# A change to a kernel

A Trainium2 kernel in raw Bass. Each change is traced through the code before it is run; then its result is given, and at the end why.

## The inputs

From the reference program:

~~~python
D_MODEL = 1024
BATCH = 1
SEQ = 512
DEPTH = 2
N_META = 16
POOL_WIDTH = D_MODEL // 2
POOL_WINDOWS = (2, 4, 8, 16)
POOL_GROUPS = len(POOL_WINDOWS)
POOL_GROUP_DIM = POOL_WIDTH // POOL_GROUPS
N_HEADS = 8
QK_NOPE_DIM = 64
QK_ROPE_DIM = 32
QK_HEAD_DIM = QK_NOPE_DIM + QK_ROPE_DIM
V_HEAD_DIM = 64
MLA_WIDTH = N_HEADS * V_HEAD_DIM
KV_LORA_RANK = 256
Q_LORA_RANK = 768
ROPE_THETA = 10000.0
NORM_EPS = 1e-6
Q_BLOCK = 128
MASK_VALUE = -1e30
IN_SPLITS = (POOL_WIDTH, POOL_WIDTH, Q_LORA_RANK, KV_LORA_RANK, QK_ROPE_DIM, MLA_WIDTH, D_MODEL, D_MODEL)
D_IN = sum(IN_SPLITS)
IN_SPLIT_POINTS = tuple(int(v) for v in np.cumsum(IN_SPLITS)[:-1])
DEPTH_2 = 1
N_ATTN_HEADS = 8
SUB_HEAD_DIM = 64
V_HEAD_DIM_2 = 2 * SUB_HEAD_DIM
ATTN_WIDTH = N_ATTN_HEADS * V_HEAD_DIM_2
LAMBDA_BASE = 0.8
LAMBDA_AMP = 0.6
LAMBDA_RATE = 0.3
LRU_WIDTH = 1024
LRU_BLOCKS = 8
LRU_BLOCK_DIM = LRU_WIDTH // LRU_BLOCKS
CONV_WIDTH = 4
CONV_PAD_LEFT = (CONV_WIDTH - 1) // 2
LRU_C = 8.0
def setup_inputs(seed=0):
    out = dict(first_inputs(seed))
    for name, value in second_inputs(seed + 1).items():
        if name != "x":
            out[name + "_2"] = value
    return out
def setup_inputs(seed=0):
    import zlib
    import numpy as np
    out = dict(_drawn_inputs(seed))
    spreads = {}
    factors = {'norm_gain': 3.384,
     'pool_scale': 7.432,
     'q_a_norm_gain': 8.0,
     'kv_a_norm_gain': 8.0,
     'q_norm_gain': 8.0,
     'k_norm_gain': 8.0,
     'b_gates_2': 47.126,
     'q_norm_gain_2': 24.272,
     'k_norm_gain_2': 12.934,
     'attn_subln_gain_2': 109.695,
     'lru_ba_2': 200.0,
     'lru_bi_2': 200.0,
     'norm2_gain_2': 9.779,
     'b_group_router_2': 34.634,
     'b_expert_router_2': 44.8,
     'norm1_gain_2': 3.254,
     'lambda_q1_2': 6.163,
     'lambda_k1_2': 5.797,
     'lambda_k2_2': 5.626,
     'conv_w_2': 27.728,
     'conv_b_2': 64.0,
     'lru_wa_2': 45.512,
     'lru_wi_2': 43.408,
     'lru_lambda_2': 41.824,
     'w_lru_o_2': 8.0}
    for name, (base, spread) in spreads.items():
        noise = np.random.default_rng([zlib.crc32(name.encode()), seed]).standard_normal(out[name].shape)
        drawn = base * np.exp(spread * noise) if base else spread * noise
        out[name] = __import__('jax').numpy.asarray(drawn.astype(out[name].dtype))
    for name, factor in factors.items():
        out[name] = (out[name] * factor).astype(out[name].dtype)
    return out
~~~

## The kernel

This version passes the check below. Parts that the changes do not touch are left out, as marked.

~~~python
import math
from contextlib import ExitStack
import numpy as np
import concourse.bass as bass
from concourse import mybir
from concourse.alu_op_type import AluOpType as ALU
F32 = mybir.dt.float32
I32 = mybir.dt.int32
F32R = mybir.dt.float32r
U32 = mybir.dt.uint32
ACT = mybir.ActivationFunctionType
AX = mybir.AxisListType
P = 128
D = 1024
DC = D // P
SEQ = 512
META = 16
T = META + SEQ
HALF = T // 2
LAYERS = 2
HEADS = 8
NOPE, ROPE, VD = 64, 32, 64
QK = NOPE + ROPE
# ... lines 24 to 26 left out
PG = POOLW // P
# ... lines 28 to 31 left out
PAD = 16
LV = 22
C_U, C_Z, C_Q, C_ROPE, C_ZM, C_GP, C_GM = 0, 512, 1024, 2048, 2080, 2592, 3616
# ... lines 35 to 42 left out
ACCS = 4
# ... lines 44 to 46 left out
K_LT = K_TIE + 16
K_IOTA = K_LT + P
K_TOKEN = K_IOTA + P
# ... lines 50 to 58 left out
SUB = 64
# ... lines 60 to 99 left out
    inv = (10000.0 ** (-(np.arange(0, SUB, 2, dtype=np.float32) / np.float32(SUB)).astype(np.float64)))
# ... lines 101 to 104 left out
class Counts:
# ... lines 106 to 110 left out
        self.layer, self.before = None, {}
    def mark(self, sem, label=None, by=1):
        if self.layer == 0:
            self.before.setdefault(sem.name, self.value.get(sem.name, 0))
        self.value[sem.name] = self.value.get(sem.name, 0) + by
        if label is not None:
            assert (sem.name, label, self.layer) not in self.marks, label
            self.marks[sem.name, label, self.layer] = (self.inside and self.inside[0], self.value[sem.name])
# ... lines 119 to 137 left out
    def at(self, sem, label, back=0):
        if self.known is None:
            return 1
        marks = self.known.marks
        if self.layer is not None and back and self.layer == 0:
            return self.known.before[sem.name]
        if self.layer is not None and (sem.name, label, self.layer) in marks:
            return marks[sem.name, label, self.layer - back][1]
        key = (sem.name, label, None)
        loop, v = marks[key if key in marks else (sem.name, label, LAYERS - 1)]
        return self._value(sem.name, loop, v, back)
# ... lines 149 to 157 left out
def program(nc, a, out, known=None, debug=None):
    n = Counts(known)
    mark, at, now = n.mark, n.at, n.now
    with ExitStack() as ctx:
# ... lines 162 to 171 left out
        hres, hres_split = sb_split("hres", [P, DC, T])
        h, h_split = sb_split("h", [P, DC, T])
        upad, upad_split = sb_split("upad", [P, PG, PAD + T])
        zp, zp_split = sb_split("zp", [P, PG, T])
        latent, latent_split = sb_split("latent", [P, QC + KC, T])
        krope, krope_split = sb_split("krope", [P, 2, T])
        qk, qk_split = sb_split("qk", [P, 2 * HEADS, T])
        v, v_split = sb_split("v", [P, NT, HEADS * VD])
        work, work_split = sb_split("work", [P, DC, T])
        gate = sb("gate", [P, 2, T])
# ... lines 182 to 186 left out
        lv = sb("lv", [P, LV])
# ... lines 188 to 202 left out
        inv = sb("inv", [P, T])
# ... lines 204 to 227 left out
        zp_up = [upad_split[:, g, PAD:] for g in range(PG)]
        zp_low = [zp_split[:, g, :] for g in range(PG)]
        o_up = [qk_split[:, c, :] for c in range(PG)]
        o_low = [o_split[:, c, :] for c in range(PG)]
        m_up = [zp_split[:, c, :] if c < PG else upad_split[:, c - PG, PAD:] for c in range(DC)]
        m_low = [work_split[:, c, :] for c in range(DC)]
# ... lines 234 to 308 left out
        acc = ctx.enter_context(nc.psum_tensor("acc", [P, ACCS, 2, 512], F32))
# ... lines 310 to 312 left out
        act_made = sem("act_made")
        dve_made = sem("dve_made")
        pool_made = sem("pool_made")
# ... lines 316 to 349 left out
        def layer_granules(layer):
# ... lines 351 to 353 left out
            gp, gm = cut("gp", w, C_GP, 256, 4), cut("gm", w, C_GM, 256, 4)
            pup, mup = cut("pup", a["pool_w_up"][layer], 0, 512, 2), cut("mup", a["mla_w_up"][layer], 0, 512, 2)
# ... lines 356 to 386 left out
        COLS2 = {f"{x}{i}": 1024 * j + WIDE * i
                 for j, x in enumerate(("q", "k", "v", "lx", "lg", "ga", "gl")) for i in range(4)}
# ... lines 389 to 401 left out
        for over in ("+",):
            shapes1["gate" + over], shapes1["up" + over] = (0, DC, HID), (1, DC, HID)
            shapes1["down" + over] = (2, HID // P, D)
        background = ([("z", i) for i in range(PG)] + [("pg", i) for i in range(PG)]
# ... lines 406 to 411 stand in the diff
        def gate_uses():
            order = []
            for x in background:
                if x[0] in ("z", "gp"):
                    order.append(x)
            order += [("zm", c) for c in range(PG)] + [("gm", m) for m in range(DC)]
            return {x: i for i, x in enumerate(order)}, order
        gate_no, gate_order = gate_uses()
        def gate_reader(x):
            return {"z": ("zs", x[1]), "gp": ("yp", x[1]), "zm": ("og", x[1]), "gm": ("mg", x[1])}[x[0]]
# ... lines 422 to 434 left out
        JOBS_A = ([(("c", j), f"cq{j // 2}", j % 2) for j in range(QC + KC)]
                  + [(("u", j), f"u{j // 2}", j % 2) for j in range(PG)] + [(("rope", 0), "rope", 0)])
        JOBS_B = ([(("z", j), f"z{j // 2}", j % 2) for j in range(PG)]
                  + [x for m in range(DC) for x in ((("gp", m), f"gp{m // 2}", m % 2), (("yp", m), f"pup{m // 4}", m % 4))])
        JOBS_C = ([(("zm", j), f"zm{j // 2}", j % 2) for j in range(PG)]
# ... lines 440 to 497 left out
        def _(sp):
# ... lines 499 to 501 left out
            sp.wait_ge(pool_made, at(pool_made, "vrows"))
# ... lines 503 to 511 left out
            def load_granule(i, name, src):
                slot = PLACE1[i]
                before = [x for x, place in zip(LAST1[:i], PLACE1) if place == slot]
                if before or n.layer:
                    last = before[-1] if before else [x for x, place in zip(LAST1, PLACE1) if place == slot][-1]
                    sp.wait_ge(psum_filled, at(psum_filled, spent_in(last), back=not before))
# ... lines 518 to 577 left out
            for name in GRANULES2:
# ... lines 579 to 581 left out
                else:
                    last = [x for x, place in zip(LAST1, PLACE1) if place == slot][-1]
                    sp.wait_ge(psum_filled, at(psum_filled, spent_in(last)))
# ... lines 585 to 634 left out
            if debug is not None:
                sp.wait_ge(dve_evacuated, at(dve_evacuated, ("out2", DC - 1)))
                sp.dma_start(debug, hres[:, :, :]).then_inc(stored, 16)
                sp.wait_ge(stored, 16 * QT + 16)
        @block.tensor
        def _(pe):
# ... lines 641 to 659 left out
            def drained():
                last = {x[1].name: x for users in jobs[-ACCS:] for x in users}
                for x in last.values():
# ... lines 663 to 665 left out
                slot = shapes1[name][0]
                pe.wait_ge(w1_loaded[slot], at(w1_loaded[slot], name))
            def product(label, reader, lhs, rhs, rows_=P, at_row=0, before=None):
                dst = accumulator(label, reader)
# ... lines 670 to 675 stand in the diff
                                               start=(k == 0), stop=(k == len(lhs) - 1),
                                               skip_group_check=True)
                done(ins, label)
            def product_split(label, reader, up, low, before=None):
# ... lines 680 to 682 left out
                by = pool_made if jobs_ is JOBS_B else dve_made
                pe.wait_ge(by, at(by, ("wlow",) + label))
                w1, w0 = weight_up(jobs_, j), columns(name, column, ring_split)
                last, rows_ = w1.shape[1] - 1, w1.shape[2]
# ... lines 687 to 692 stand in the diff
                            ins = nc.tensor.matmul(dst[0:rows_, half, 0:HALF], w[:, k, :], x[:, c],
                                                   start=(k == 0 and i == 0), stop=(k == last and i == 2),
                                                   skip_group_check=True)
                done(ins, label)
            def first_products():
                dst = [accumulator(("c", c), act_evacuated) for c in range(2)]
                for k in range(DC):
                    pe.wait_ge(dve_made, at(dve_made, ("hlow", k)))
                    for c in range(2):
                        if k == 0:
                            pe.wait_ge(dve_made, at(dve_made, ("wlow", "c", c)))
                        w1, w0 = weight_up(JOBS_A, c), columns("cq0", c, ring_split)
                        for half in range(2):
                            t = slice(half * HALF, (half + 1) * HALF)
                            for i, (w, x) in enumerate(((w1, h_up[k]), (w1, h_low[k]), (w0, h_up[k]))):
                                ins = nc.tensor.matmul(dst[c][:, half, 0:HALF], w[:, k, :], x[:, t],
                                                       start=(k == 0 and i == 0), stop=(k == DC - 1 and i == 2),
                                                       skip_group_check=True)
# ... lines 711 to 715 left out
            pe.wait_ge(pool_made, at(pool_made, "ones"))
            pe.wait_ge(dve_made, at(dve_made, "blank"))
            dst = accumulator("vecs", dve_evacuated)
            keep_busy(dst[:, 1, :], 7, work[:, 0, 0:512])
# ... lines 720 to 745 left out
            pe.wait_ge(pool_made, at(pool_made, "ones"))
            for n.layer in range(LAYERS):
# ... lines 748 to 760 left out
                for j in range(PG):
                    product_split(("u", j), dve_evacuated, h_up, h_low)
                    if j == 0:
                        pe.wait_ge(pool_made, at(pool_made, "ckv_sum"))
# ... lines 765 to 767 left out
                def unit(j):
# ... lines 769 to 774 left out
                    for k in range(count):
# ... lines 776 to 778 left out
                        if kind == "q":
                            if begins and k % 2 == 0:
                                pe.wait_ge(pool_made, at(pool_made, ("wlow", "qb", k // 2)))
                            w1 = q_up[k // 2][:, k % 2 * 2 * width:(k % 2 + 1) * 2 * width]
                            w0 = weight(f"qb{k // 2}", ring_split)[:, k % 2, :]
                        else:
                            w1, w0 = kv_up[:, k * D:(k + 1) * D], weight("kvb", ring_split)[:, k, :]
                        up, low = cn_up[first + k][:, t0:t0 + nt], cn_low[first + k][:, t0:t0 + nt]
                        for half in range(2):
                            c = slice(half * width, (half + 1) * width)
                            for part, (x, w) in enumerate(((up, w1), (low, w1), (up, w0))):
                                ins = nc.tensor.matmul(dst[0:nt, half, 0:width], x, w[:, c],
                                                       start=(k == 0 and part == 0), stop=(k == count - 1 and part == 2),
                                                       skip_group_check=True)
# ... lines 793 to 836 left out
                def values(pair):
                    hd, i = items[2 * pair]
                    nt = TILES[i][1]
                    pe.wait_ge(act_evacuated, at(act_evacuated, ("t", 2 * pair + 1)))
                    dst = accumulator(("o", pair), act_evacuated)
                    for j in range(i + 1):
                        nk = TILES[j][1]
                        for c in range(2):
                            ins = nc.tensor.matmul(dst[VD * c:VD * c + VD, 0, 0:nt],
                                                   v[0:nk, j, (hd + c) * VD:(hd + c + 1) * VD],
                                                   probsT[c][0:nk, j, 0:nt], start=(j == 0), stop=(j == i),
                                                   skip_group_check=True)
                    done(ins, ("o", pair))
                def back(x):
# ... lines 851 to 853 left out
                    elif kind == "pg":
                        if m == 0:
                            loaded("pg")
                        pe.wait_ge(dve_made, at(dve_made, ("mixed", m)))
                        product(x, dve_evacuated, [weight("pg")[:, m, :]], lambda k: upad[:, m, PAD:])
                    elif kind == "gp":
                        product_split(x, dve_evacuated, h_up, h_low)
                    else:
                        product_split(x, dve_evacuated, zp_up, zp_low,
                                      before=(lambda k: pe.wait_ge(pool_made, at(pool_made, ("zplow", k))))
                                      if m == 0 else None)
                for s in range(STEPS):
                    if s < len(items):
                        scores(s)
                    for x in background_at(s, STEPS):
# ... lines 869 to 878 stand in the diff
                    product_split(("gm", m), dve_evacuated, h_up, h_low)
                    product_split(("ym", m), dve_evacuated, o_up, o_low,
                                  before=(lambda k: pe.wait_ge(dve_made, at(dve_made, ("olow", k))))
                                  if m == 0 else None)
                for m in range(DC):
                    product_split(("out", m), dve_evacuated, m_up, m_low,
                                  before=(lambda k: pe.wait_ge(dve_made, at(dve_made, ("mlow", k))))
                                  if m == 0 else None)
            n.layer = None
            def product2(label, reader, lhs, rhs, before=None):
                dst = accumulator(label, reader)
                for k, w in enumerate(lhs):
                    if before:
                        before(k)
                    ins = nc.tensor.matmul(dst[:, 0, :], w, rhs(k), start=(k == 0), stop=(k == len(lhs) - 1))
                done(ins, label)
            def product3(label, reader, up, low, before=None):
# ... lines 896 to 898 left out
                by = pool_made if i in LOW_BY_POOL else dve_made
                pe.wait_ge(by, at(by, ("wlow",) + label))
                w1, w0 = weight2_up(i), columns2(name, j, ring_split)
                for k in range(DC):
                    if before:
                        before(k)
                    for i, (w, x) in enumerate(((w1, up[k]), (w1, low[k]), (w0, up[k]))):
# ... lines 906 to 912 left out
            def wide_pair(label, reader, name, i, pair, before=None):
# ... lines 914 to 917 left out
                w1, w0 = wide_up(i), weight2(name, ring_split)
                for side in range(2):
                    rows_ = slice((2 * pair + side) * P, (2 * pair + side + 1) * P)
# ... lines 921 to 968 left out
            def lx_passes(step):
                for x in range(passes_to[step], passes_to[step + 1]):
# ... lines 971 to 977 left out
                    w1, w0 = weight2_up(i), columns2(f"lx{c // 2}", c % 2, ring_split)
                    w, moved = ((w1, h2_up), (w1, h2_low), (w0, h2_up))[part]
                    ins = nc.tensor.matmul(lx_at[-1], w[:, k, :], moved[k], start=x == 0, stop=x == LX_PASSES - 1,
                                           skip_group_check=True)
# ... lines 982 to 1024 left out
            def lru(u):
# ... lines 1026 to 1029 left out
                if d == 0:
                    pe.wait_ge(pool_made, at(pool_made, ("conv", c)))
# ... lines 1032 to 1095 left out
            for i in range(QT):
                for j in range(i + 1):
                    lhs = late(K_LT, P) if j == i else ones[:, :]
# ... lines 1099 to 1243 left out
        def _(act):
# ... lines 1245 to 1248 left out
            def flat2(x):
                return x.rearrange("p (a t) -> p a t", a=2)
            for i in range(4):
                act.dma_start(xin[:, i, :], a["x"][0, i * P:(i + 1) * P, :]).then_inc(x_loaded, 16)
            act.dma_start(metain[0:META, :], a["meta_tokens"]).then_inc(x_loaded, 16)
            act.wait_ge(dve_made, at(dve_made, "angles"))
            nc.scalar.activation(sinT, krope[NOPE:QK, 0, :], ACT.Sin).then_inc(act_made, 1)
# ... lines 1256 to 1259 left out
            def squares(c, of, label):
                by = act_evacuated if of in [("x", i) for i in X_BY_ACT] else dve_evacuated
                act.wait_ge(by, at(by, of))
                nc.scalar.activation(latent[:, c, :], hres[:, c, :], ACT.Square).then_inc(squared, 1)
                mark(squared, label)
            def upper(dst, src, label):
                nc.scalar.activation(dst, src, ACT.Copy).then_inc(act_made, 1)
                mark(act_made, label)
            def weights_upper(jobs_, i):
                if i < len(jobs_):
# ... lines 1270 to 1278 left out
                    elif jobs_ is JOBS_A:
                        if n.layer:
                            act.wait_ge(psum_filled, at(psum_filled, ("ym" if i < 2 else "out", DC - 1), back=1))
# ... lines 1282 to 1288 left out
            def weights2_upper(i):
                if i < len(JOBS_2):
# ... lines 1291 to 1293 left out
                    if i < 4:
                        act.wait_ge(psum_filled, at(psum_filled, ("ym" if i < 2 else "out", DC - 1)))
# ... lines 1296 to 1302 left out
            def h_upper(c, of):
# ... lines 1304 to 1306 left out
                nc.scalar.activation(h_up[c], hres[:, c, :], ACT.Copy, scale=vecs[:, g:g + 1]).then_inc(act_made, 1)
# ... lines 1308 to 1327 left out
            for n.layer in range(LAYERS):
# ... lines 1329 to 1337 left out
                for c in range(QC + KC):
# ... lines 1339 to 1342 left out
                    nc.scalar.activation(flat2(latent[:, c, :]), src, ACT.Copy).then_inc(act_evacuated, 1)
# ... lines 1344 to 1385 left out
                def unit_root(j):
# ... lines 1387 to 1390 left out
                    nc.scalar.activation(x, x, ACT.Sqrt, scale=1.0 / QK, bias=small[0:nt, 1:2]).then_inc(act_made, 1)
                    mark(act_made, ("root", kind, i))
                def unit_turned(j):
# ... lines 1394 to 1399 left out
                    nc.scalar.activation((qT if kind == "q" else kT)[0:QK, :, t0:t0 + nt], src, ACT.Copy,
                                         scale=small[0:QK, g:g + 1]).then_inc(act_evacuated, 1)
# ... lines 1402 to 1412 left out
                def gate_free(x):
                    i = gate_no[x]
                    if i >= 2:
                        y = gate_reader(gate_order[i - 2])
                        s_ = dve_evacuated if y[0] in ("z", "yp") else dve_made
                        act.wait_ge(s_, at(s_, y))
                    return gate[:, i % 2, :]
# ... lines 1420 to 1426 stand in the diff
                    if s < len(items):
                        hd, i = items[s]
                        t0, nt = TILES[i]
# ... lines 1430 to 1434 left out
                        nc.scalar.activation(
                            probs[s % 3][0:nt, 0:t0 + nt],
                            acc[0:nt, slot, :, :].rearrange("p a b -> p (a b)")[:, 0:t0 + nt],
                            ACT.Exp, scale=SCALE1, bias=small[0:nt, 2 + s % 3:3 + s % 3],
# ... lines 1439 to 1453 left out
                    if 2 <= s < len(items) + 2:
# ... lines 1455 to 1461 left out
                        ins = nc.scalar.activation(probsT[s % 2][0:META, 0, 0:nt], src[0:META, 0, 0:nt], ACT.Copy)
                        if i:
                            ins = nc.scalar.activation(probsT[s % 2][:, 1:i + 1, 0:nt], src[:, 1:i + 1, 0:nt], ACT.Copy)
                        ins.then_inc(act_evacuated, 1)
                        mark(act_evacuated, ("t", s - 2))
# ... lines 1467 to 1473 stand in the diff
                        weights_upper(JOBS_C, 2 * (s - STEPS + 3))
# ... lines 1475 to 1492 stand in the diff
                    if m:
                        merged_upper(m - 1)
                    weights_upper(JOBS_C, job_no["ym", m][1] + 4)
# ... lines 1496 to 1498 left out
                for m in range(DC):
                    weights_upper(JOBS_C, job_no["out", m][1] + 4)
                    if here + 1 < LAYERS:
# ... lines 1502 to 1505 left out
                    else:
                        act.wait_ge(dve_evacuated, at(dve_evacuated, ("out", m)))
                        n.layer = None
                        nc.scalar.activation(h2_up[m], xr[:, m, :], ACT.Copy, scale=vec2[:, V_N1 + m:V_N1 + m + 1])\
# ... lines 1510 to 1513 left out
                    if m in (4, 5) and here + 1 < LAYERS:
# ... lines 1515 to 1525 left out
            def evacuated(ins, label):
                ins.then_inc(act_evacuated, 1)
                mark(act_evacuated, label)
            def made(ins, label):
                ins.then_inc(act_made, 1)
                mark(act_made, label)
# ... lines 1532 to 1623 left out
            for c in range(DC + LAG):
# ... lines 1625 to 1627 left out
                if c >= LAG:
# ... lines 1629 to 1631 left out
                    elif i == 0:
                        act.wait_ge(pool_made, at(pool_made, ("conv", DC - 1)))
# ... lines 1634 to 1637 left out
            for c in range(DC):
                act.wait_ge(pool_made, at(pool_made, ("lgs", c)))
# ... lines 1640 to 1812 left out
            act.sem_inc(all_stored, 1)
        @block.vector
        def _(dve):
# ... lines 1816 to 1824 stand in the diff
                dve.wait_ge(dve_step, now(dve_step))
            def made(ins, label):
                ins.then_inc(dve_made, 1)
                mark(dve_made, label)
            def evacuated(ins, label):
                ins.then_inc(dve_evacuated, 1)
                mark(dve_evacuated, label)
            stt, ts = nc.vector.scalar_tensor_tensor, nc.vector.tensor_scalar
            made(nc.vector.memset(work[:, 0, 0:512], 0.0), "blank")
# ... lines 1834 to 1839 left out
            nc.vector.tensor_copy(ang[:, 0:META], const[NOPE:QK, K_META:K_META + META])
            chain(nc.vector.tensor_copy(ang[:, META:T], krope[NOPE:QK, 0, META:T].bitcast(I32)))
            chain(ts(ang[:, META:T], ang[:, META:T], float(META), None, ALU.add))
# ... lines 1843 to 1860 left out
            def lower(dst, src, up, label, of):
                dve.wait_ge(act_made, at(act_made, of))
                made(nc.vector.tensor_tensor(dst, src, up.bitcast(F32), ALU.subtract), label)
# ... lines 1864 to 1911 left out
            for n.layer in range(LAYERS):
# ... lines 1913 to 1975 left out
                def mixed(g):
                    w = 2 ** (g + 1)
                    dve.wait_ge(pool_made, at(pool_made, ("window", g)))
# ... lines 1979 to 1997 left out
                def unit_normed(j):
# ... lines 1999 to 2006 left out
                    if kind == "q":
                        src = acc[0:nt, slot, :, 0:HEADS * QK // 2].rearrange("p a (h c) -> p a h c", c=QK)
                        inv = x.rearrange("p (a h) -> p a h", a=2).unsqueeze(3).to_broadcast([nt, 2, HEADS // 2, QK])
# ... lines 2010 to 2017 left out
                    else:
                        src = acc[0:nt, slot, :, :].rearrange("p a (h c) -> p a h c", h=HEADS // 2)[:, :, :, 0:NOPE]
                        inv = x.rearrange("p (a h) -> p a h", a=2).unsqueeze(3).to_broadcast([nt, 2, HEADS // 2, NOPE])
                        evacuated(nc.vector.tensor_tensor(y.rearrange("p (a h) c -> p a h c", a=2)[:, :, :, 0:NOPE], src, inv,
# ... lines 2022 to 2025 left out
                for j in range(UNITS):
                    unit_sums(j)
                    unit_normed(j)
                    if j == 0:
                        lower(weight("kvb", ring_split), weight("kvb"), kv_up.rearrange("p (k m) -> p k m", k=KC),
# ... lines 2031 to 2034 left out
                def gate_free(x):
                    i = gate_no[x]
                    if i >= 2:
                        y = gate_reader(gate_order[i - 2])
                        s_ = dve_evacuated if y[0] == "yp" else dve_made
                        dve.wait_ge(s_, at(s_, y))
# ... lines 2041 to 2067 stand in the diff
                    t0, nt = TILES[i]
                    r = small[0:nt, 5 + s % 3:6 + s % 3]
                    dve.wait_ge(act_evacuated, at(act_evacuated, ("s", s)))
                    chain(nc.vector.reciprocal(r, r))
# ... lines 2072 to 2086 left out
                        normalise(s - 1)
                    for x in background_at(s, STEPS):
                        back(x)
                for i in range(4):
# ... lines 2091 to 2120 stand in the diff
                        merged_lower(m - 1)
# ... lines 2122 to 2137 stand in the diff
                        if m:
                            dve.wait_ge(dve_evacuated, at(dve_evacuated, ("out", m - 1)))
                        n.layer = here + 1
                        if m:
# ... lines 2142 to 2150 left out
                    if m in (4, 5) and here + 1 == LAYERS:
# ... lines 2152 to 2155 left out
                if here + 1 < LAYERS:
# ... lines 2157 to 2408 left out
            tokens = spread(late(K_TOKEN, 4), 16)
# ... lines 2410 to 2424 left out
            def weights_low(j):
                i, half = divmod(j, 2)
                dve.wait_ge(w_up_made, j + 1)
                nc.vector.tensor_tensor(granule_half(i, half, "low"), granule_half(i, half, "raw"),
                                        granule_half(i, half, "up").bitcast(F32), ALU.subtract).then_inc(w_low_made, 1)
# ... lines 2430 to 2544 left out
        def _(pool):
            nc.gpsimd.memset(vrows2, 0.0).then_inc(pool_step, 1)
            mark(pool_step)
            nc.gpsimd.memset(vrows, 0.0).then_inc(pool_made, 1)
            mark(pool_made, "vrows")
            nc.gpsimd.memset(ones[:, :], 1.0).then_inc(pool_made, 1)
            mark(pool_made, "ones")
            def chain(ins):
                ins.then_inc(pool_step, 1)
                mark(pool_step)
                pool.wait_ge(pool_step, now(pool_step))
# ... lines 2556 to 2571 left out
            def low_part(dst, src, up, of, label):
                pool.wait_ge(act_made, at(act_made, of))
                nc.gpsimd.tensor_tensor(dst, src, up.bitcast(F32), ALU.subtract).then_inc(pool_made, 1)
                mark(pool_made, label)
# ... lines 2576 to 2579 left out
            for n.layer in range(LAYERS):
                pool.wait_ge(square_sum, at(square_sum, "sum", back=1))
                for c in range(1, QC + KC):
# ... lines 2583 to 2594 left out
                    else:
                        ins.then_inc(pool_made, 1)
                        mark(pool_made, "ckv_sum")
                def heads_low(j):
                    low_part(weight(f"qb{j}", ring_split).rearrange("p k m -> p (k m)"),
                             weight(f"qb{j}").rearrange("p k m -> p (k m)"), q_up[j], ("wup", "qb", j), ("wlow", "qb", j))
                heads_low(0)
                for g in range(PG):
# ... lines 2603 to 2612 left out
                    for j, dst in enumerate(order):
# ... lines 2614 to 2617 left out
                        ins = nc.gpsimd.tensor_tensor(dst[:, lo:], src[:, lo:], src[:, lo - sh:PAD + T - sh], ALU.add)
                        src = dst
                        if j < g:
                            chain(ins)
                    ins.then_inc(pool_made, 1)
# ... lines 2623 to 2634 stand in the diff
                label, name, j = JOBS_2[i]
                pool.wait_ge(act_made, at(act_made, ("wup",) + label))
                nc.gpsimd.tensor_tensor(columns2(name, j, ring_split), columns2(name, j), weight2_up(i).bitcast(F32),
                                        ALU.subtract).then_inc(pool_made, 1)
                mark(pool_made, ("wlow",) + label)
            for c in range(DC):
# ... lines 2641 to 2644 left out
                else:
                    pool.wait_ge(pool_made, at(pool_made, ("conv", c - 1)))
# ... lines 2647 to 2656 left out
                nc.gpsimd.tensor_tensor(lru_x[:, c, 0:S], y, z, ALU.add).then_inc(pool_made, 1)
                mark(pool_made, ("conv", c))
            for c in range(DC):
                pool.wait_ge(act_evacuated, at(act_evacuated, ("lg", c)))
                nc.gpsimd.tensor_tensor(gelu[c], gelu[c], inv2, ALU.mult).then_inc(pool_made, 1)
# ... lines 2662 to 2717 left out
~~~

## The check

Each version is built for the chip and then run in the instruction-level simulator with its race detector on. The run must end, and the outputs must be finite and agree with the reference within bounds. A version can fail by a data race, a semaphore race, a deadlock, NaN or inf, wrong values, a read of memory that it has not written, or a refusal by the build. The simulator fills memory that was never written with NaN and refuses most reads of bytes that still belong to an earlier tile.

## Change 1, to the kernel above

~~~diff
--- before.py
+++ after.py
@@ -406,6 +406,11 @@
                       + [x for m in range(DC) for x in (("gp", m), ("yp", m))])
         items_of = [[(2 * pair + j, i) for pair in range(HEADS // 2) for i in tiles_of(l) for j in range(2)]
                     for l in range(LAYERS)]
+        LAST_ONLY = ("z", "pg", "gp", "yp", "zm", "gm", "ym", "out")
+        def without_meta(label):
+            return n.layer == LAYERS - 1 and label[0] in LAST_ONLY
+        def kept(x):
+            return x[:, META:] if n.layer == LAYERS - 1 else x
         def background_at(step, steps):
             lo, hi = -(-step * len(background) // steps), -(-(step + 1) * len(background) // steps)
             return background[lo:hi]
@@ -670,6 +675,10 @@
                 for k, w in enumerate(lhs):
                     if before:
                         before(k)
+                    if without_meta(label):
+                        ins = nc.tensor.matmul(dst[at_row:at_row + rows_, 0, :], w, rhs(k)[:, META:],
+                                               start=(k == 0), stop=(k == len(lhs) - 1), skip_group_check=True)
+                        continue
                     for half in range(2):
                         ins = nc.tensor.matmul(dst[at_row:at_row + rows_, half, 0:HALF], w,
                                                rhs(k)[:, half * HALF:(half + 1) * HALF],
@@ -687,6 +696,12 @@
                 for k in range(last + 1):
                     if before:
                         before(k)
+                    if without_meta(label):
+                        for i, (w, x) in enumerate(((w1, up[k]), (w1, low[k]), (w0, up[k]))):
+                            ins = nc.tensor.matmul(dst[0:rows_, 0, :], w[:, k, :], x[:, META:T],
+                                                   start=(k == 0 and i == 0), stop=(k == last and i == 2),
+                                                   skip_group_check=True)
+                        continue
                     for half in range(2):
                         c = slice(half * HALF, (half + 1) * HALF)
                         for i, (w, x) in enumerate(((w1, up[k]), (w1, low[k]), (w0, up[k]))):
@@ -869,10 +884,10 @@
                         back(x)
                     if s < BEHIND:
                         unit_turn(UNITS - BEHIND + s)
+                    if s >= 4 and s % 2 == 0:
+                        values(s // 2 - 2)
                     if 2 <= s < len(items) + 2:
                         turn(s - 2)
-                    if s >= 4 and s % 2 == 0:
-                        values(s // 2 - 2)
                 for c in range(PG):
                     product_split(("zm", c), dve_evacuated, h_up, h_low)
                 for m in range(DC):
@@ -1420,7 +1435,8 @@
                 def back(x):
                     if x[0] in ("z", "gp"):
                         act.wait_ge(dve_evacuated, at(dve_evacuated, x))
-                        src, dst = (zp[:, x[1], :], gate_free(x)) if x[0] == "z" else (gate[:, gate_no[x] % 2, :],) * 2
+                        src, dst = (kept(zp[:, x[1], :]), kept(gate_free(x))) if x[0] == "z" else \
+                            (kept(gate[:, gate_no[x] % 2, :]),) * 2
                         nc.scalar.activation(dst, src, ACT.Tanh, scale=0.5).then_inc(act_made, 1)
                         mark(act_made, ("tanh",) + x)
                 for s in range(STEPS):
@@ -1467,7 +1483,7 @@
                     for x in background_at(s, STEPS):
                         if x[0] == "pg":
                             act.wait_ge(dve_evacuated, at(dve_evacuated, x))
-                            upper(zp_up[x[1]], zp[:, x[1], :], ("zpup", x[1]))
+                            upper(kept(zp_up[x[1]]), kept(zp[:, x[1], :]), ("zpup", x[1]))
                         else:
                             weights_upper(JOBS_B, job_no[x][1] + 2)
                     if s in (STEPS - 3, STEPS - 2):
@@ -1475,18 +1491,18 @@
                         weights_upper(JOBS_C, 2 * (s - STEPS + 3) + 1)
                 for c in range(PG):
                     act.wait_ge(dve_evacuated, at(dve_evacuated, ("zm", c)))
-                    nc.scalar.activation(gate_free(("zm", c)), krope[:, c % 2, :], ACT.Tanh, scale=0.5).then_inc(act_made, 1)
+                    nc.scalar.activation(kept(gate_free(("zm", c))), kept(krope[:, c % 2, :]), ACT.Tanh, scale=0.5).then_inc(act_made, 1)
                     mark(act_made, ("tanh", "zm", c))
                     weights_upper(JOBS_C, c + 4)
                 for c in range(PG):
                     act.wait_ge(dve_made, at(dve_made, ("og", c)))
-                    upper(o_up[c], o[:, c, :], ("oup", c))
+                    upper(kept(o_up[c]), kept(o[:, c, :]), ("oup", c))
                 def merged_upper(m):
                     act.wait_ge(dve_made, at(dve_made, ("mg", m)))
-                    upper(m_up[m], work[:, m, :], ("mup", m))
+                    upper(kept(m_up[m]), kept(work[:, m, :]), ("mup", m))
                 for m in range(DC):
                     act.wait_ge(dve_evacuated, at(dve_evacuated, ("gm", m)))
-                    g = gate[:, gate_no["gm", m] % 2, :]
+                    g = kept(gate[:, gate_no["gm", m] % 2, :])
                     nc.scalar.activation(g, g, ACT.Tanh, scale=0.5).then_inc(act_made, 1)
                     mark(act_made, ("tanh", "gm", m))
                     weights_upper(JOBS_C, job_no["gm", m][1] + 4)
@@ -1816,9 +1832,11 @@
             def result(label):
                 dve.wait_ge(psum_filled, at(psum_filled, label))
                 slot = n.slot((label))
-                return acc[:, slot, :, 0:HALF]
+                return acc[:, slot, 0, :] if without_meta(label) else acc[:, slot, :, 0:HALF]
             def flat2(x):
                 return x.rearrange("p (a t) -> p a t", a=2)
+            def tokens(x):
+                return x[:, META:T] if n.layer == LAYERS - 1 else flat2(x)
             def chain(ins):
                 ins.then_inc(dve_step, 1)
                 mark(dve_step)
@@ -2041,27 +2059,27 @@
                     return gate[:, i % 2, :]
                 def z_gated(m):
                     dve.wait_ge(act_made, at(act_made, ("tanh", "z", m)))
-                    made(stt(out=zp[:, m, :], in0=gate[:, gate_no["z", m] % 2, :], scalar=1.0, in1=zp[:, m, :],
+                    made(stt(out=kept(zp[:, m, :]), in0=kept(gate[:, gate_no["z", m] % 2, :]), scalar=1.0, in1=kept(zp[:, m, :]),
                              op0=ALU.add, op1=ALU.mult), ("zs", m))
                 def back(x):
                     kind, m = x
                     src = result(x)
                     if kind == "z":
-                        evacuated(nc.vector.tensor_tensor(flat2(zp[:, m, :]), src, flat2(inv[:, :]), ALU.mult), x)
+                        evacuated(nc.vector.tensor_tensor(tokens(zp[:, m, :]), src, tokens(inv[:, :]), ALU.mult), x)
                         if m:
                             z_gated(m - 1)
                     elif kind == "pg":
                         if m == 0:
                             z_gated(PG - 1)
                         dve.wait_ge(dve_made, at(dve_made, ("zs", m)))
-                        evacuated(stt(out=flat2(zp[:, m, :]), in0=src, scalar=lv[:, 16 + m:17 + m],
-                                      in1=flat2(zp[:, m, :]), op0=ALU.mult, op1=ALU.mult), x)
+                        evacuated(stt(out=tokens(zp[:, m, :]), in0=src, scalar=lv[:, 16 + m:17 + m],
+                                      in1=tokens(zp[:, m, :]), op0=ALU.mult, op1=ALU.mult), x)
                     elif kind == "gp":
-                        evacuated(nc.vector.tensor_tensor(flat2(gate_free(x)), src, flat2(inv[:, :]), ALU.mult), x)
+                        evacuated(nc.vector.tensor_tensor(tokens(gate_free(x)), src, tokens(inv[:, :]), ALU.mult), x)
                     elif kind == "yp":
                         dve.wait_ge(act_made, at(act_made, ("tanh", "gp", m)))
                         g = gate[:, gate_no["gp", m] % 2, :]
-                        evacuated(stt(out=flat2(work[:, m, :]), in0=flat2(g), scalar=1.0, in1=src,
+                        evacuated(stt(out=tokens(work[:, m, :]), in0=tokens(g), scalar=1.0, in1=src,
                                       op0=ALU.add, op1=ALU.mult), x)
                 def normalise(s):
                     hd, i = items[s]
@@ -2091,30 +2109,28 @@
                     weights_lower(JOBS_C, i)
                 def out_gated(c):
                     dve.wait_ge(act_made, at(act_made, ("tanh", "zm", c)))
-                    g = gate[:, gate_no["zm", c] % 2, :]
-                    chain(stt(out=g, in0=g, scalar=1.0, in1=krope[:, c % 2, :], op0=ALU.add, op1=ALU.mult))
+                    g = kept(gate[:, gate_no["zm", c] % 2, :])
+                    chain(stt(out=g, in0=g, scalar=1.0, in1=kept(krope[:, c % 2, :]), op0=ALU.add, op1=ALU.mult))
                     if c == 0:
                         dve.wait_ge(act_evacuated, at(act_evacuated, ("o", len(items) // 2 - 1)))
-                        if n.layer == LAYERS - 1:
-                            dve.wait_ge(pool_made, at(pool_made, "no_meta"))
-                    made(nc.vector.tensor_tensor(o[:, c, :], o[:, c, :], g, ALU.mult), ("og", c))
+                    made(nc.vector.tensor_tensor(kept(o[:, c, :]), kept(o[:, c, :]), g, ALU.mult), ("og", c))
                 for c in range(PG):
                     src = result(("zm", c))
                     if c >= 2:
                         dve.wait_ge(dve_made, at(dve_made, ("og", c - 2)))
-                    evacuated(nc.vector.tensor_tensor(flat2(krope[:, c % 2, :]), src, flat2(inv[:, :]), ALU.mult),
+                    evacuated(nc.vector.tensor_tensor(tokens(krope[:, c % 2, :]), src, tokens(inv[:, :]), ALU.mult),
                               ("zm", c))
                     if c:
                         out_gated(c - 1)
                     weights_lower(JOBS_C, c + 4)
                 out_gated(PG - 1)
                 for c in range(PG):
-                    lower(o_low[c], o[:, c, :], o_up[c], ("olow", c), ("oup", c))
+                    lower(kept(o_low[c]), kept(o[:, c, :]), kept(o_up[c]), ("olow", c), ("oup", c))
                 def merged_lower(m):
-                    lower(m_low[m], work[:, m, :], m_up[m], ("mlow", m), ("mup", m))
+                    lower(kept(m_low[m]), kept(work[:, m, :]), kept(m_up[m]), ("mlow", m), ("mup", m))
                 for m in range(DC):
                     src = result(("gm", m))
-                    evacuated(nc.vector.tensor_tensor(flat2(gate_free(("gm", m))), src, flat2(inv[:, :]), ALU.mult),
+                    evacuated(nc.vector.tensor_tensor(tokens(gate_free(("gm", m))), src, tokens(inv[:, :]), ALU.mult),
                               ("gm", m))
                     weights_lower(JOBS_C, job_no["gm", m][1] + 4)
                     if m:
@@ -2122,16 +2138,16 @@
                     src = result(("ym", m))
                     dve.wait_ge(act_made, at(act_made, ("tanh", "gm", m)))
                     g = gate[:, gate_no["gm", m] % 2, :]
-                    evacuated(stt(out=flat2(g), in0=flat2(g), scalar=1.0, in1=src, op0=ALU.add, op1=ALU.mult),
+                    evacuated(stt(out=tokens(g), in0=tokens(g), scalar=1.0, in1=src, op0=ALU.add, op1=ALU.mult),
                               ("ym", m))
                     dve.wait_ge(dve_evacuated, at(dve_evacuated, ("ym", m)))
-                    made(nc.vector.tensor_tensor(work[:, m, :], work[:, m, :], g, ALU.add), ("mg", m))
+                    made(nc.vector.tensor_tensor(kept(work[:, m, :]), kept(work[:, m, :]), kept(g), ALU.add), ("mg", m))
                     weights_lower(JOBS_C, job_no["ym", m][1] + 4)
                 merged_lower(DC - 1)
                 here = n.layer
                 for m in range(DC):
                     src = result(("out", m))
-                    evacuated(stt(out=flat2(hres[:, m, :]), in0=src, scalar=0.25, in1=flat2(hres[:, m, :]),
+                    evacuated(stt(out=tokens(hres[:, m, :]), in0=src, scalar=0.25, in1=tokens(hres[:, m, :]),
                                   op0=ALU.mult, op1=ALU.add), ("out", m))
                     weights_lower(JOBS_C, job_no["out", m][1] + 4)
                     if here + 1 < LAYERS:
@@ -2623,12 +2639,9 @@
                     mark(pool_made, ("window", g))
                 for i in range(len(JOBS_B)):
                     weights_low_part(JOBS_B, i)
-                    if i == 1 and n.layer == LAYERS - 1:
-                        nc.gpsimd.memset(o[:, :, 0:META], 0.0).then_inc(pool_made, 1)
-                        mark(pool_made, "no_meta")
                     if JOBS_B[i][0] == ("yp", 0):
                         for g in range(PG):
-                            low_part(zp_low[g], zp[:, g, :], zp_up[g], ("zpup", g), ("zplow", g))
+                            low_part(kept(zp_low[g]), kept(zp[:, g, :]), kept(zp_up[g]), ("zpup", g), ("zplow", g))
                 sum_squares("sq", "sum")
             n.layer = None
             def weights2_lower(i):
~~~

### Trace

1. The diff, hunk by hunk.
- New helpers `without_meta(label)` (last layer, kinds in `LAST_ONLY`) and `kept(x)` (`x[:, META:]` on layer 1).
- `product`: one matmul per k into `dst[.., 0, :]`, moving operand `rhs(k)[:, META:]`.
- `product_split`: three matmuls per k into `dst[0:rows_, 0, :]`, moving operand `x[:, META:T]`.
- PE step loop: `values(s // 2 - 2)` now comes before `turn(s - 2)`. This touches `probsT`, the accumulator order, `psum_filled` and `act_evacuated`.
- ACT hunks: Tanh and `upper` operands on `zp`, `gate`, `krope`, `o`, `work` and their `_up` views wrapped in `kept`.
- DVE `result` returns `acc[:, slot, 0, :]`, and `tokens` is new.
- DVE hunks: `flat2` becomes `tokens`, plain operands become `kept`, and the wait on `"no_meta"` is removed.
- Pool: the memset of `o[:, :, 0:META]` and its `pool_made` increment are removed, and the `low_part` operands are wrapped in `kept`.

2. Matmul shapes. T = 528 and META = 16, so `META:T` is 512 columns. `acc` is `[P, 4, 2, 512]` fp32, so `dst[:, 0, :]` is 512 × 4 = 2048 bytes. The Trainium skill, "PSUM — Partial Sum Buffer", allows one bank of 512 fp32 per matmul, which this fills exactly. For `pg`, `upad[:, m, PAD:]` has 528 columns and `[:, META:]` leaves 512. `zp_up` and `m_up` are also 528 wide, and `16:528` lies inside them. The offset is 64 bytes, a multiple of the element size. `start` is set at k = 0, i = 0 only, and one group occupies the bank.

3. Does `done(ins, label)` still get the last matmul? The `continue` skips only the `half` loop, so `ins` holds the final matmul of the last k. One increment per label remains.

4. Do writer and reader agree on the layout? PE and DVE call the same `without_meta`. All eight kinds are read by DVE through `result`: z, pg, gp, yp in `back`, then zm, gm, ym, out. Each is paired with `tokens(...)`, which is `[128, 512]` on layer 1 and `[128, 2, 264]` on layer 0. Kind `u` is not in `LAST_ONLY` and keeps both halves. Each instruction takes one PSUM input, on DVE.

5. `n.layer` inside the DVE `out` loop. That loop sets `n.layer = here + 1` under `if here + 1 < LAYERS`. If it stayed 1 for m = 1 of layer 0, `result` and `tokens` would take the short form. The existing `at(psum_filled, ("out", m))` in `result` also keys on `n.layer`: with layer 1 it would name the next layer's product, which PE makes only after this evacuation. The later test `here + 1 == LAYERS` is in the same loop. The restoring line is in lines 2142 to 2150, which are left out. On ACT, the code after `n.layer = None` uses no `kept`.

6. The name `tokens`. Line 2409 of the DVE body has `tokens = spread(late(K_TOKEN, 4), 16)`. The `def tokens` runs at the top of the body, the layer loop uses it, and the reassignment comes after that loop. Every call sees the function.

7. The removed memset. Its only wait was `dve.wait_ge(pool_made, at(pool_made, "no_meta"))`, removed with it. The increment and its `mark` go together, so later `pool_made` values drop by one on both sides. The layer-1 readers of `o` are `out_gated`, `upper(o_up)` and `lower(o_low)`, and all now read columns 16 to 527. The `ym` matmuls read `o_up` and `o_low` at `META:T`. No printed reader of columns 0 to 15 remains. The neighbouring Pool instructions, `weights_low_part` and `low_part`, wait on `act_made` themselves.

8. Stale meta columns. On layer 1, columns 0 to 15 of `zp`, `gate`, `work` and `hres` keep earlier written data. `sum_squares("sq", "sum")` still runs per layer, over bytes that were written. Second-phase reads use `xr` and `h2_up`, whose definitions are left out. Reads of `inv` are narrowed only.

9. The swap: the data dependency of `values`. With pair = s/2 − 2, it waits on `act_evacuated` at `("t", 2 * pair + 1)` = `("t", s − 3)`. At s = 4, pair 0 needs `("t", 1)`, marked by ACT in step 3 after `turn(1)`, which PE issues in step 3. At s = 10 it needs `("t", 7)` from step 9. On layer 0, five tiles give 40 items, and pair 19 at s = 42 needs `("t", 39)` from step 41. The wait always points at an earlier step, so it forms no cycle alone.

10. The swap: reuse of `probsT`. ACT in step s writes `probsT[s % 2]` and marks `("t", s − 2)`. At s = 4 it writes `probsT[0]` for item 2, while `values(0)` reads `probsT[0]` and `probsT[1]`, items 0 and 1. ACT must read the result of `turn(2)`, so it waits on `psum_filled` for it. In the new order `values(0)` precedes `turn(2)` on PE. The Trainium skill, "TensorE: Matmul & The Clock Gate", states that matmuls start and end in program order, and transposes are matmuls. So that wait now also covers the read by `values`. At s = 5, `probsT[1]` is overwritten after `turn(3)`, later still. Any explicit wait on `("o", pair)` is computed through `at` and follows the new count.

11. The swap: slots and cycles. Slots come from `accumulator` and `n.slot(label)`, so readers follow the new numbering. `drained` reads `jobs[-ACCS:]`, which points to a rotation of four slots where a job waits for the reader of the job four earlier. An even step without background jobs now allocates s, o, t, and an odd step s, t. Around s = 6 the order is s(5), t(3), s(6), o(1), t(4), s(7), t(5), s(8), o(2).
- o(1) follows s(5), t(3), s(6), and reuses the slot of t(2), evacuated in ACT step 4.
- t(4) reuses the slot of s(5), from step 5.
- s(7) reuses that of t(3), from step 5.
- t(5) reuses that of s(6), and s(8) that of o(1), both from step 6.
- o(2) reuses that of t(4), from step 6.

Each wait is on a job that PE issued earlier. A cycle needs ACT to evacuate o(1) only after something PE issues from s(8) on. In the old order o(1) was reused by t(6) in the same step 8. The ACT evacuation of `("o", pair)` is in lines 1439 to 1461, left out. Background jobs add slots per step and shorten these distances, and their DVE readers sit in the same step s. No printed line closes a cycle.

12. Weighing. The narrowing to 512 columns is consistent across PE, ACT, DVE and Pool, fits one bank, and keeps the semaphore counts label-driven. The riskiest new access is the `values` read of `probsT` against ACT's rewrite, closed by `values(s // 2 - 2)` standing before `turn(s - 2)` on an in-order engine, together with `pe.wait_ge(act_evacuated, at(act_evacuated, ("t", 2 * pair + 1)))`. What remains possible is, first, a slot cycle through the omitted ACT lines, and second, a race on the meta columns in omitted code. Neither follows from the printed lines. The version is expected to pass.

Verdict before the run: it passes the check (chance of passing: 80 in 100).

### Result

The version passed the check. It also gave the right result on a Trainium2 chip.

## Why change 1 passed

A near version read memory that it had not written, or went out of bounds:

~~~text
RuntimeError: Attempt to read data for sbuf tensor zp (id: 17) accessed memory that's potentially conflicting with
  - zp_split (line 165, 
~~~

From that version to this one (the hunks that bear on the fault; 4 others are left out):

~~~diff
--- before.py
+++ after.py
@@ -410,4 +410,6 @@
         def without_meta(label):
             return n.layer == LAYERS - 1 and label[0] in LAST_ONLY
+        def kept(x):
+            return x[:, META:] if n.layer == LAYERS - 1 else x
         def background_at(step, steps):
             lo, hi = -(-step * len(background) // steps), -(-(step + 1) * len(background) // steps)
@@ -1434,5 +1436,6 @@
                     if x[0] in ("z", "gp"):
                         act.wait_ge(dve_evacuated, at(dve_evacuated, x))
-                        src, dst = (zp[:, x[1], :], gate_free(x)) if x[0] == "z" else (gate[:, gate_no[x] % 2, :],) * 2
+                        src, dst = (kept(zp[:, x[1], :]), kept(gate_free(x))) if x[0] == "z" else \
+                            (kept(gate[:, gate_no[x] % 2, :]),) * 2
                         nc.scalar.activation(dst, src, ACT.Tanh, scale=0.5).then_inc(act_made, 1)
                         mark(act_made, ("tanh",) + x)
@@ -1481,5 +1484,5 @@
                         if x[0] == "pg":
                             act.wait_ge(dve_evacuated, at(dve_evacuated, x))
-                            upper(zp_up[x[1]], zp[:, x[1], :], ("zpup", x[1]))
+                            upper(kept(zp_up[x[1]]), kept(zp[:, x[1], :]), ("zpup", x[1]))
                         else:
                             weights_upper(JOBS_B, job_no[x][1] + 2)
@@ -2057,5 +2060,5 @@
                 def z_gated(m):
                     dve.wait_ge(act_made, at(act_made, ("tanh", "z", m)))
-                    made(stt(out=zp[:, m, :], in0=gate[:, gate_no["z", m] % 2, :], scalar=1.0, in1=zp[:, m, :],
+                    made(stt(out=kept(zp[:, m, :]), in0=kept(gate[:, gate_no["z", m] % 2, :]), scalar=1.0, in1=kept(zp[:, m, :]),
                              op0=ALU.add, op1=ALU.mult), ("zs", m))
                 def back(x):
@@ -2639,10 +2640,7 @@
                 for i in range(len(JOBS_B)):
                     weights_low_part(JOBS_B, i)
-                    if i == 1 and n.layer == LAYERS - 1:
-                        nc.gpsimd.memset(o[:, :, 0:META], 0.0).then_inc(pool_made, 1)
-                        mark(pool_made, "no_meta")
                     if JOBS_B[i][0] == ("yp", 0):
                         for g in range(PG):
-                            low_part(zp_low[g], zp[:, g, :], zp_up[g], ("zpup", g), ("zplow", g))
+                            low_part(kept(zp_low[g]), kept(zp[:, g, :]), kept(zp_up[g]), ("zpup", g), ("zplow", g))
                 sum_squares("sq", "sum")
             n.layer = None
~~~

The weak point is `zp`, whose bytes are also written under the name `zp_split`. On layer 0, Pool's `low_part(zp_low[g], ...)` and then, for `m < PG`, ACT's `upper(m_up[m], ...)` write all 528 columns through `zp_split`.

In the original kernel, the layer-1 `z` evacuation wrote `flat2(zp[:, m, :])`, all 528 columns under the name `zp`, before any full-width read of `zp[:, m, :]`. That protected the full-width reads. With `tokens(zp[:, m, :])` this evacuation rewrites only columns 16 to 527, so column 0 of `zp[:, 0, :]` still belongs to `zp_split`.

The near version had the narrowed writer and full-width readers, and its message names exactly `zp` against `zp_split`. It names no instruction. The likely one is the first reader, the ACT Tanh on `zp[:, x[1], :]` for `("z", 0)` on layer 1.

`kept` closes this. That Tanh, `z_gated`, `upper(kept(zp_up[x[1]]), kept(zp[:, x[1], :]), ...)` and `low_part(..., kept(zp[:, g, :]), ...)` all read only the 512 rewritten columns.

The deciding rule comes from the check and its message: the simulator refuses most reads of bytes last written under another tensor's name. The near version's matmuls take `META:T` only, so its stale columns would likely not reach an output on a chip (not run).

The trace in hindsight. The trace reached the pass without finding the real risk. It ranked `probsT` first and never noticed that `zp_split` still owns column 0 of `zp[:, 0, :]`. Step 8, "keep earlier written data", asks only whether the bytes were written, not under which name. Steps 1 and 4, which list narrowed readers beside narrowed writers, carry the outcome.

Several steps rested on left-out lines: step 5 (restoring `n.layer`), step 7 (the wait in `weights_low_part`), step 8 (`sum_squares`), step 9 (five tiles, 40 items), step 10 (ACT's wait for `turn`) and step 11 (four-slot rotation). The run ended with no deadlock and no reported race, which settles both doubts of step 12 for that run.

To carry over. When a change narrows the columns that a writer fills in a buffer with a second name, such as `zp` and `zp_split`, list every later reader. Check that each reads only columns rewritten under its own name since the other name last wrote them.
